# A change to a kernel

A Trainium2 kernel in raw Bass. Each change is traced through the code before it is run; then its result is given, and at the end why.

## The inputs

From the reference program:

~~~python
D_MODEL = 1024
BATCH = 1
SEQ = 256
DEPTH = 4
N_MIXERS = 3
ROPE_THETA = 500000.0
EPS = 1e-6
Q_BLOCK = 128
MASK_VALUE = -1e30
A_HEADS = 8
A_HEAD_DIM = D_MODEL // A_HEADS // 2
A_V_DIM = 2 * A_HEAD_DIM
A_ROT = A_HEAD_DIM // 4
B_HEADS = 16
B_Q_RANK = 384
B_KV_RANK = 256
B_NOPE = 64
B_ROPE = 32
B_V = 64
C_GROUPS = ((128, 1), (512, 4), (2048, 16))
C_HEADS = 16
C_HEAD_DIM = 64
C_ROT = C_HEAD_DIM // 4
C_BLOCK = 64
FFN_DIM = -(-8 * D_MODEL // (3 * 256)) * 256
N_A = (DEPTH + 2) // 3
N_B = (DEPTH + 1) // 3
N_C = DEPTH // 3
DEPTH_2 = 2
POOL_GROUPS = 4
POOL_GROUP_DIM = 64
POOL_WINDOWS = (2, 4, 8, 16)
D_POOL = POOL_GROUPS * POOL_GROUP_DIM
D_CONV = 256
CONV_WIDTH = 31
N_HEADS = 8
N_KV_HEADS = 2
HEAD_DIM = 64
D_ATTN = N_HEADS * HEAD_DIM
D_KV = N_KV_HEADS * HEAD_DIM
IDX_HEADS = 8
IDX_DIM = 64
TOPK_MAX = 256
ROPE_THETA_2 = 10000.0
N_BRANCH = 3
D_IN = sum(IN_SIZES)
D_FF = 2816
FFN_CONV_WIDTH = 3
LN_EPS = 1e-5
DEEPNORM_ALPHA = (2 * DEPTH_2) ** 0.25
def setup_inputs(seed=0):
    out = dict(first_inputs(seed))
    for name, value in second_inputs(seed + 1).items():
        if name != "x":
            out[name + "_2"] = value
    return out
def setup_inputs(seed=0):
    import zlib
    import numpy as np
    out = dict(_drawn_inputs(seed))
    spreads = {}
    factors = {'final_norm': 2.731,
     'a_subln': 2.762,
     'b_q_norm': 8.0,
     'b_kv_norm': 7.553,
     'b_in_2': 5.649,
     'conv_dw_b_2': 8.0,
     'conv_ln_g_2': 8.0,
     'conv_ln_b_2': 21.382,
     'ffn_dw_b_2': 6.285,
     'pool_scale_2': 4.004}
    for name, (base, spread) in spreads.items():
        noise = np.random.default_rng([zlib.crc32(name.encode()), seed]).standard_normal(out[name].shape)
        drawn = base * np.exp(spread * noise) if base else spread * noise
        out[name] = jnp.asarray(drawn.astype(out[name].dtype))
    for name, factor in factors.items():
        out[name] = (out[name] * factor).astype(out[name].dtype)
    return out
~~~

## The kernel

This version passes the check below. Parts that the changes do not touch are left out, as marked.

~~~python
import math
from contextlib import ExitStack
import numpy as np
import concourse.bass as bass
from concourse import mybir
F32 = mybir.dt.float32
F32R = mybir.dt.float32r
I32 = mybir.dt.int32
ALU = mybir.AluOpType
ACT = mybir.ActivationFunctionType
AX = mybir.AxisListType
P = 128
T = 256
NT = T // P
D = 1024
KT = D // P
# ... lines 17 to 24 left out
HD = 64
# ... lines 26 to 37 left out
SWAP_16 = [*range(16, 32), *range(16)]
# ... lines 39 to 58 left out
B_FIRST, B_WO = 6, 20
# ... lines 60 to 108 left out
        self.bank, self.free, self.done, self.step_done, self.step_free = bank, free, 0, 0, 0
class Unit:
    def __init__(self, index, loads, span=0, step_done=0):
        self.index, self.loads, self.slot = index, loads, index % SLOTS
# ... lines 113 to 117 left out
def build(nc, t, stages=99):
    with ExitStack() as ctx:
# ... lines 120 to 127 left out
        hT = sb("hT", [P, KT, T])
# ... lines 129 to 131 left out
        sq = sb("sq", [P, KT, T])
        pres = sb("pres", [P, 6 * T])
        rots = sb("rots", [P, 4 * T])
        tab = sb("tab", [P, 6, T])
# ... lines 136 to 158 left out
        with ExitStack() as area:
            Q = sb("Q", [P, 6144], where=area)
            K = sb("K", [P, 6144], where=area)
            V = sb("V", [P, 6144], where=area)
# ... lines 163 to 200 left out
        pre = [pres[:, 2 * T * i:2 * T * (i + 1)] for i in range(3)]
# ... lines 202 to 216 left out
        rawB = V[:, 4608:4608 + 3 * T].rearrange("p (m n) -> p m n", n=T)
        latB = hT[:, 0:2, :]
        tabB = hT[:, 4:6, :]
        kr = hT[:, 6, :]
# ... lines 221 to 280 left out
        gains_landed = {"sq": sem("gains_landed_sq"), "Z": sem("gains_landed_z")}
# ... lines 282 to 287 left out
        kr_ready = sem("kr_ready")
# ... lines 289 to 292 left out
        lat_squares = sem("lat_squares")
        lat_vars = sem("lat_vars")
        lat_std = sem("lat_std")
        lat_ready = sem("lat_ready")
# ... lines 297 to 405 left out
        def _(pe):
# ... lines 407 to 417 left out
            def close(ins, *what):
                n_done[0] += 1
                ins.then_inc(pe_done, 1)
                for w in what:
                    w.done = n_done[0]
# ... lines 423 to 437 left out
            def parts(u, width):
                return view(width)(w_hi[u.slot]), view(width)(w_lo[u.slot])
# ... lines 440 to 444 left out
            def tiles(outs, w, cols, src, k=KT, gate=None, halved=False):
                for j in range(k):
                    if halved and j == k // 2:
                        pe.wait_ge(lo_ready, 1)
                    if gate is not None:
                        pe.wait_ge(h_ready, gate + j + 1)
                    s = [x[:, j, :] for x in src]
                    for m, (o, c) in enumerate(zip(outs, cols)):
                        mm = product(o, [x[:, j, c:c + P] for x in w], s, j == 0 and m == 0, j == k - 1)
                return mm
            def halves(bank):
                return [banks[bank][:, 0:T], banks[bank][:, T:2 * T]]
# ... lines 457 to 507 left out
            def norm_sums():
# ... lines 509 to 513 left out
            def norm_spread():
# ... lines 515 to 610 left out
            def first_by_tokens(u, gate, at):
                w, held = parts(u, 256), []
                for tt in range(NT):
# ... lines 614 to 616 left out
                    for n, k in enumerate(SPLIT_TILES):
                        if n % 2 == 0:
                            pe.wait_ge(h_ready, gate + (KT * tt + n) // 2 + 1)
# ... lines 620 to 668 left out
            def wo(name, l, tag, bank0, src_items=None, src=h, between=None):
                base = None if src_items else count(h_ready, 4) - 4
                def ready(n, i):
# ... lines 672 to 681 left out
            def ffn(name_up, name_down, l, tag, in_tokens=None):
                gate = count(h_ready, KT) - KT
# ... lines 684 to 728 left out
                def ready(n, i):
# ... lines 730 to 736 left out
            def attn_a(i):
                l = i // 3
                gate = count(h_ready, KT) - KT
# ... lines 740 to 772 left out
                def turn_back(pair):
                    pe.wait_ge(head_scaled, count(head_scaled))
                    if pair and A_OUT_BANK[pair - 1] == A_OUT_BANK[pair]:
                        pe.wait_ge(h_ready, gate + KT + pair)
# ... lines 777 to 781 left out
                def between(t):
# ... lines 783 to 790 left out
                    if t == A_WO:
                        pe.wait_ge(h_ready, gate + KT + 2)
                for n, (kind, pair) in enumerate(A_UNITS):
                    u = next_unit(block_loads("a_w_qkv", l, 1024 * "qkv".index(kind) + 256 * pair))
                    w = parts(u, 256)
                    x = open_item(n % 2)
                    x.pre = n % 3
                    if n == 0:
                        close(tiles(halves(x.bank), w, (0, P), h, gate=gate, halved=i == 0), x, u)
                    for half in range(2):
                        if kind == "v":
                            mm = token_major(halves(x.bank)[half], w, slice(0, 256), half)
                        elif n:
                            mm = tiles([halves(x.bank)[half]], w, (half * P,), h)
                        if half and n:
                            close(mm, x, u)
                        if (n, half) == (1, 1):
                            norm_sums()
                        if (n, half) == (2, 0):
                            norm_spread()
# ... lines 811 to 818 left out
            def attn_b(i):
                gate = count(h_ready, KT) - KT
                rot0 = count(rot_ready, 8) - 8
                us, raw_items, xs = [], [], []
# ... lines 823 to 859 left out
                def between(t):
                    if t == B_STATS:
                        pe.wait_ge(lat_squares, count(lat_squares, 3))
                        stat.append(open_item(4, released=False))
                        stats(4, 0, sq, range(3))
                        close(stats(4, 2, sq, range(3, 5)), stat[0])
# ... lines 866 to 869 left out
                        close(spread(7, T, 2, rs_heads), stat[1])
                    if t in B_SCORES_AT:
                        scores(B_SCORES_AT[t])
                    for hd, bank in B_TURN_AT.get(t, ()):
                        turn(hd, bank)
                    if t in B_VALUES_AT:
                        values(B_VALUES_AT[t])
                wa = rows_of("b_w_a", 0)
                for n in range(3):
                    if n < 2:
                        u = next_unit(block_loads("b_w_a", 0, 256 * n))
                    else:
# ... lines 882 to 890 stand in the diff
                wq = rows_of("b_w_qb", 0)
                lat = (lat_hi, lat_lo)
                slot = B_FIRST
                lat0 = count(lat_ready, 5) - 5
                def next_item():
                    x = open_item(len(xs) % 3)
                    xs.append(x)
                    return x
                for kind, n in B_UNITS:
                    if kind == "q":
                        u = next_unit([(lambda s, z=z: s[:, 0:1152].rearrange("p (k n) -> p k n", n=384)[:, :, 192 * z:192 * z + 192],
                                        wq[:, :, n * 384 + 192 * z:n * 384 + 192 * z + 192]) for z in range(2)])
                        w = [x[:, 0:1152].rearrange("p (k n) -> p k n", n=384) for x in (w_hi[u.slot], w_lo[u.slot])]
                        pe.wait_ge(lat_ready, lat0 + 3)
                        for m in range(2):
                            x = next_item()
                            x.pre = 2 * n + m
# ... lines 908 to 914 left out
                            between(slot)
                            slot += 1
                    else:
                        u = next_unit(deep_loads("b_w_kvb", 0, 0, n * 1024))
                        w = parts(u, 1024)
                        pe.wait_ge(lat_ready, lat0 + 5)
                        for m in range(4):
                            x = next_item()
                            for hh in range(2):
                                col = (2 * m + hh) * P
                                for j in range(2):
                                    mm = product(halves(x.bank)[hh], [y[:, j, col:col + P] for y in w],
# ... lines 927 to 929 left out
                            if m % 2:
                                between(slot)
                                slot += 1
# ... lines 933 to 943 left out
                        between(slot)
                        slot += 1
                    us.append(u)
                for name, what in (("units", us), ("raw", raw_items), ("q", q_items), ("k", k_items), ("v", v_items), ("S", S),
# ... lines 948 to 955 left out
            def attn_c(i):
                gate = count(h_ready, KT) - KT
                rot0 = count(rot_ready, 8 * C_GROUPS) - 8 * C_GROUPS
                us, xs, vs = [], [], {}
                S, TT, O = {}, {}, []
# ... lines 961 to 1038 left out
            def mix(l):
                gate = count(h_ready, KT) - KT
# ... lines 1041 to 1234 left out
        def _(sp):
            sp.dma_start(xrows, t["x"][0].rearrange("(t p) n -> p t n", p=P)).then_inc(x_landed, 16)
            def load(u, loads):
                for dst, src in loads:
                    sp.dma_start(dst(raw[u.slot]), src).then_inc(landed[u.slot], 16)
# ... lines 1240 to 1247 left out
            while n < len(units):
                u = units[n]
                if n == SLOTS:
# ... lines 1251 to 1255 left out
                    for (a, b, col) in ((0, P, Z_V), (P, P + 8, Z_WI)):
                        sp.dma_start(brow[0:1, :, a:b], t["b_in_2"][:, col:col + b - a].unsqueeze(0)).then_inc(consts_landed, 16)
# ... lines 1258 to 1291 left out
        def _(pool):
# ... lines 1293 to 1301 left out
            def split_hidden():
                def step(j, at, n, i=None):
                    k = tiles_before + n + 1
                    pool.wait_ge(product_ready, k if i is None else i * 3 + k)
                    gp.tensor_copy(hid_hi[:, at], hT[:, j, :]).then_inc(hid_step, 1)
# ... lines 1307 to 1316 left out
            def add_squares():
                pool.wait_ge(squares_ready, added[0])
                pool.wait_ge(h_ready, added[1])
                gp.tensor_tensor(sq[:, 0:4, :], sq[:, 0:4, :], sq[:, 4:8, :], ALU.add).then_inc(squares_added, 1)
                pool.wait_ge(squares_added, added[2] + 1)
                gp.tensor_tensor(sq[:, 0:2, :], sq[:, 0:2, :], sq[:, 2:4, :], ALU.add).then_inc(squares_added, 1)
                added[2] += 2
            for kind, arg in phases():
# ... lines 1325 to 1333 left out
                if kind == "B":
                    seen_b += 1
                    pool.wait_ge(kr_ready, seen_b)
                    gp.tensor_copy(kT[64:96, 0:B_HEADS, :],
                                   kr[64:96, :].unsqueeze(1).to_broadcast([32, B_HEADS, T])).then_inc(kr_spread, 1)
# ... lines 1339 to 1373 left out
        def _(act):
            tally = {}
            fn = nc.scalar.activation
# ... lines 1377 to 1381 left out
            def freed(x):
                act.wait_ge(bank_free[x.bank], x.free)
            def free(ins, x):
                ins.then_inc(bank_free[x.bank], 1)
            def round_unit(slot, nth, i=None, step=0):
                act.wait_ge(landed[slot], 32 * nth if i is None else i * (32 * step) + 32 * nth)
                nc.scalar.copy(w_hi[slot][:], raw[slot][:]).then_inc(hi_ready, 1)
# ... lines 1389 to 1396 left out
            def refill(u, i=None):
                if i is None and u.index + SLOTS >= total[0]:
                    return
                done(u, i)
                round_unit(u.slot, u.index // SLOTS + 2, i, u.span // SLOTS)
# ... lines 1402 to 1426 left out
            def second():
                act.wait_ge(angles_ready, 2)
                fn(tabd[:, 1, :], red, ACT.Sin)
                fn(tabd[:, 0, :], scr, ACT.Sin, scale=-1.0, bias=eps[:, 2:3]).then_inc(sines_ready, 1)
            def rms(source, at, ordered):
                freed(items["start"][1])
                for j, x in enumerate(source):
                    freed(x)
                    for k in (2 * j, 2 * j + 1):
                        fn(ordered(h_hi[:, k, :], False), ordered(xT[:, k, :], True), ACT.Identity,
# ... lines 1437 to 1441 left out
                for j in range(4):
                    s = slice(2 * j, 2 * j + 2)
                    fn(ordered(sq[:, s, :], False), ordered(xT[:, s, :], True), ACT.Square).then_inc(squares_ready, 1)
                if late:
                    refill(late.pop())
                else:
                    round_unit(2, 1)
            def norm_deviation():
                deviation(items[norm[0]][0], ((0, 2, D),))
            def whole_deviation(x, n, e, out):
                done(x)
                free(fn(out, banks[x.bank][:, 0:T], ACT.Sqrt, scale=1.0 / n, bias=eps[:, e:e + 1]), x)
            def deviation(s, spans, e=0):
                done(s)
                for a, b, n in spans:
                    ins = fn(std[:, a:b], banks[s.bank][:, a:b], ACT.Sqrt, scale=1.0 / n, bias=eps[:, e:e + 1])
                free(ins, s)
            norm = [None]
            def pair_of(x):
                return banks[x.bank][:].rearrange("p (m n) -> p m n", m=2)
            def attn_a(i):
# ... lines 1463 to 1467 left out
                def evict(n):
# ... lines 1469 to 1471 left out
                    if kind == "v":
                        for tt in range(NT):
                            ins = fn(vA[:, tt, 256 * pair:256 * pair + 256], pair_of(x)[:, tt, :], ACT.Identity,
                                     scale=rs[:, tt:tt + 1], bias=eps[:, 3:4])
                        free(ins, x)
                    else:
                        before = [r for r, m in enumerate(rotations) if m < n and xs[m].pre == x.pre]
                        if before:
                            act.wait_ge(rot_ready, rotated + before[-1] + 1)
                        free(fn(pre[x.pre][:], banks[x.bank][:], ACT.Copy, scale=HD ** -0.5 if kind == "q" else 1.0), x)
                for t_ in range(A_WO + 8):
                    n, half = t_ // 2, t_ % 2
                    if t_ == 3:
                        norm_deviation()
# ... lines 1486 to 1495 left out
                    if t_ in A_SCORES_AT:
                        hd = A_SCORES_AT[t_]
                        for z, s in enumerate(S[hd]):
                            act.wait_ge(negmax_ready, count(negmax_ready))
                            for tt in range(NT):
                                k = 2 * z + tt
                                ins = fn(expoA[hd % 4][:, k * T:(k + 1) * T], banks[s.bank][:, tt * T:(tt + 1) * T], ACT.Exp,
# ... lines 1503 to 1505 left out
                    if t_ in A_SUMS_AT:
# ... lines 1507 to 1510 left out
                        fn(sq[:, 4:6, :], pair_of(O[g]), ACT.Square).then_inc(head_squares, 1)
                    if t_ in A_NORM_AT:
# ... lines 1513 to 1515 left out
                        fn(std_heads[:, c], std_heads[:, c], ACT.Sqrt, scale=1.0 / P, bias=eps[:, 0:1]).then_inc(head_std, 1)
                    if t_ in A_OUT_AT:
# ... lines 1518 to 1520 left out
                        fn(o_hi[:, 2 * g:2 * g + 2, :], pair_of(b), ACT.Identity, scale=subg[:, l:l + 1],
                           bias=eps[:, 3:4]).then_inc(hi_part, 1)
                    if half and n < len(A_UNITS):
                        refill(us[n])
                    elif half and n < len(A_UNITS) + 3:
                        refill(wo_units[n - len(A_UNITS)])
                late.append(wo_units[3])
            def attn_b(i):
                us, raw_items, q, k, v, S, TT, O, stat = (items[i, name] for name in ("units", "raw", "q", "k", "v", "S", "T", "O",
                                                                                     "stat"))
                wo_units = items[(i, "wo"), "units"][0]
                gain = ROW["b_q_norm"]
                rotated = count(rot_ready, 8) - 8
                def high_part(n, m):
                    j = gain + 2 * n + m
                    fn(lat_hi[:, 2 * n + m, :], pair_of(raw_items[n])[:, m, :], ACT.Identity, scale=pcol[:, j:j + 1],
# ... lines 1537 to 1546 stand in the diff
                high_part(1, 0)
                refill(us[1])
                done(raw_items[2])
                fn(sq[:, 4, :], pair_of(raw_items[2])[:, 0, :], ACT.Square).then_inc(lat_squares, 1)
                free(nc.scalar.copy(rawB[:, 1:3, :], pair_of(raw_items[2])), raw_items[2])
                refill(us[2])
                act.wait_ge(lat_vars, 1)
                fn(std_heads[:, 0:4], std_heads[:, 0:4], ACT.Sqrt, bias=eps[:, 0:1]).then_inc(lat_std, 1)
                count(rs_ready, 2)
                slot = B_FIRST
                def softmax(t_):
                    for hd, bank in B_TURN_AT.get(t_, ()):
                        if hd >= 4:
                            act.wait_ge(pe_done, TT[hd - 4].used)
                        done(TT[hd])
                        free(nc.scalar.copy(expoBT[hd % 4], banks[bank][:]), TT[hd])
                    if t_ in B_SCORES_AT:
                        pair = B_SCORES_AT[t_]
                        for e, s in enumerate(S[pair]):
                            hd = 2 * pair + e
                            act.wait_ge(negmax_ready, count(negmax_ready))
                            for tt in range(NT):
                                ins = fn(expoB[hd % 8][:, tt * T:(tt + 1) * T], banks[s.bank][:, tt * T:(tt + 1) * T], ACT.Exp,
                                         bias=negmax[hd % 4][:, tt:tt + 1], accum_out=esum[hd % 4][:, tt:tt + 1])
                            free(ins, s)
                    if t_ in B_VALUES_AT and B_VALUES_AT[t_] % 2:
                        g = B_VALUES_AT[t_] // 2
                        done(O[g])
                        nc.scalar.copy(h_hi[:, 2 * g:2 * g + 2, :], pair_of(O[g])).then_inc(hi_part, 1)
# ... lines 1576 to 1579 left out
                for n, (kind, m) in enumerate(B_UNITS):
                    if kind == "q":
                        for z in (2 * m, 2 * m + 1):
                            x = q[z]
                            done(x)
                            if z == 2:
                                act.wait_ge(kr_ready, 1)
                            if z >= 3:
                                act.wait_ge(rot_ready, rotated + z - 2)
                            free(fn(pre[z % 3][0:96, :], banks[x.bank][0:96, :], ACT.Copy,
# ... lines 1590 to 1594 left out
                            softmax(slot)
                            slot += 1
                            if z % 2:
                                refill(us[3 + n])
                    else:
                        for z in range(4 * m, 4 * m + 4):
                            evict_k(z)
                            if z % 2:
                                softmax(slot)
                                slot += 1
# ... lines 1605 to 1609 left out
                        softmax(slot)
                        slot += 1
                for t_ in range(B_WO, B_WO + 8):
                    softmax(t_)
# ... lines 1614 to 1616 left out
            def attn_c(i):
                us, xs = items[i, "units"], items[i, "x"]
                S, TT, O = items[i, "S"], items[i, "T"], items[i, "O"]
# ... lines 1620 to 1623 left out
                def evict(n):
# ... lines 1625 to 1627 left out
                    if kind == "v":
                        for tt in range(NT):
                            ins = fn(vC[:, quad % 2, tt, g, :], pair_of(x)[:, tt, :], ACT.Identity,
                                     scale=rs[:, tt:tt + 1], bias=eps[:, 3:4])
                        free(ins, x)
                    else:
                        before = [r for r, m in enumerate(rotations) if m < n and xs[m].pre == x.pre]
                        if before:
                            act.wait_ge(rot_ready, rotated + before[-1] + 1)
                        free(fn(pre[x.pre][:], banks[x.bank][:], ACT.Copy, scale=-HD ** -0.5 if kind == "q" else 1.0), x)
                for n in range(len(C_UNITS) + 4):
                    for half in range(2):
                        t_ = 2 * n + half
                        if t_ == 4:
                            norm_deviation()
# ... lines 1643 to 1653 left out
                        if t_ - 1 in C_SCORES_AT:
                            pair, tt = C_SCORES_AT[t_ - 1]
                            for e in range(2):
                                hd = 2 * pair + e
                                freed(S[pair, tt][e])
# ... lines 1659 to 1661 left out
                        if t_ in C_VALUES_AT and C_VALUES_AT[t_] % 2:
# ... lines 1663 to 1665 left out
                            nc.scalar.copy(out, pair_of(O[g]).rearrange("p m (c u) -> p m c u", c=4)).then_inc(hi_part, 1)
# ... lines 1667 to 1674 left out
            def ffn(tag, before):
                head, body, tail = items[tag, "up"]
                def step(j, n, u, x, i=None):
# ... lines 1678 to 1680 left out
                    fn(pre[j][:, 0:T], pre[j][:, 0:T], ACT.Silu).then_inc(gate_ready, 1)
# ... lines 1682 to 1694 left out
            def ln(tag, source, last):
# ... lines 1696 to 1715 left out
                def round_rows(tt):
                    for at, j in enumerate(SPLIT_TILES[::2]):
# ... lines 1718 to 1721 left out
                        else:
                            act.wait_ge(h_ready, items["gate", k] + 4 * tt + at - 1)
# ... lines 1724 to 1748 left out
            def mix(l):
# ... lines 1750 to 1758 left out
                def evict(kind):
# ... lines 1760 to 1771 left out
                    elif kind in M_TURNED:
# ... lines 1773 to 1775 left out
                        offset(lambda m: pre[x.pre][:, m * T:(m + 1) * T], x, (B_KI, B_QI, B_QI + 2, B_K, B_Q, B_Q + 2)[k],
                               tiles=2 if k else 1, scale=-HD ** -0.5 if kind in ("q0", "q1") else 1.0)
# ... lines 1778 to 1781 left out
                for t_ in range(2 * len(M_UNITS)):
# ... lines 1783 to 1792 left out
                    if M_CLN_AT.get(t_) == 1:
                        act.wait_ge(centred, count(centred))
                        fn(sq[:, 0:2, :], conv_y[:], ACT.Square).then_inc(squares_ready, 1)
# ... lines 1796 to 1805 left out
                    if M_VALUES_AT.get(t_, 0) % 2:
                        g = M_VALUES_AT[t_] // 2
                        done(O[g])
                        nc.scalar.copy(attn_hi[:, 2 * g:2 * g + 2, :], pair_of(O[g])).then_inc(hi_part, 1)
# ... lines 1810 to 1825 left out
                    if t_ == 43:
                        fn(gates[:, 8:16, :], gates[:, 8:16, :], ACT.Sigmoid).then_inc(gates_ready, 1)
                    if t_ == 44:
                        fn(gates[:, 16:22, :], gates[:, 16:22, :], ACT.Sigmoid).then_inc(gates_ready, 1)
                def round_part(m):
                    act.wait_ge(to_split, count(to_split))
                    nc.scalar.copy(h_hi[:, 2 * m:2 * m + 2, :], hT[:, 2 * m:2 * m + 2, :]).then_inc(hi_part, 1)
# ... lines 1833 to 1839 left out
            def ffn2(tag, l, before):
                head, body, tail = items[tag, "up"]
                w, b = ROW["ffn_dw_w_2"] + l * FCW * 44 + 2 * 44, ROW["ffn_dw_b_2"] + l * 44
                def step(n, j, u, x, i=None):
# ... lines 1844 to 1854 left out
                    fn(pre[j][:, 0:T], pre[j][:, 0:T], ACT.Silu).then_inc(gate_ready, 1)
# ... lines 1856 to 1865 left out
            for kind, arg in phases():
                if kind == "lambda":
                    act.wait_ge(lam_sums, 1)
                    fn(lame[:], lams[:], ACT.Exp).then_inc(lam_exps, 1)
# ... lines 1870 to 1888 left out
        def _(dve):
# ... lines 1890 to 1898 left out
            def freed(x, i=None):
                dve.wait_ge(bank_free[x.bank], x.free if i is None else i * x.step_free + x.free)
            def free(ins, x):
                ins.then_inc(bank_free[x.bank], 1)
            def link(ins, behind=0):
                steps[0] += 1
                ins.then_inc(dve_step, 1)
                if steps[0] > behind:
                    dve.wait_ge(dve_step, steps[0] - behind)
            def rest(slot, nth, i=None, step=0):
                dve.wait_ge(hi_ready, nth if i is None else i * step + nth)
                v_.tensor_tensor(w_lo[slot][:], raw[slot][:], w_hi[slot][:].bitcast(F32), ALU.subtract).then_inc(lo_ready, 1)
# ... lines 1911 to 1918 left out
            def add_squares():
                n = count(squares_added, 2) - 1
                dve.wait_ge(squares_ready, count(squares_ready, 4))
                v_.tensor_tensor(sq[:, 0:4, :], sq[:, 0:4, :], sq[:, 4:8, :], ALU.add).then_inc(squares_added, 1)
                dve.wait_ge(squares_added, n)
                v_.tensor_tensor(sq[:, 0:2, :], sq[:, 0:2, :], sq[:, 2:4, :], ALU.add).then_inc(squares_added, 1)
            def refill(u, i=None):
                if i is None and u.index + SLOTS >= total[0]:
                    return
                rest(u.slot, u.index + SLOTS + 1, i, u.span)
# ... lines 1929 to 1966 left out
            def lambdas():
                dve.wait_ge(lam_landed, 16 * 8)
                for n in range(2):
                    ins = v_.tensor_tensor(lamp[:, 2 * n:2 * n + 2, :], lamv[:, 4 * n:4 * n + 2, :],
# ... lines 1971 to 2050 left out
            def spread_out(dst, table=None):
                b = items[norm[0]][1]
                done(b)
                r = banks[b.bank][:, 0:T]
                if table is None:
                    free(v_.tensor_copy(dst, r), b)
                else:
                    free(v_.tensor_tensor(dst, table, r.unsqueeze(1).to_broadcast([P, 2, T]), ALU.mult), b)
                freed(b)
# ... lines 2060 to 2070 left out
            def rotate(n, x, r, dst, cos, sin, i=None, lo=0, hi=P, tiles=2, ready=rot_ready):
# ... lines 2072 to 2082 left out
                v_.tensor_tensor(dst, dst, r3, ALU.add).then_inc(ready, 1)
            def swap_rotate(x, dst, cos, sin, swap, lo=0, hi=P, tiles=2, ready=rot_ready):
                w = tiles * T
                freed(x)
                shape = [hi - lo, tiles, T]
                def wide(tb):
                    return tb[lo:hi, :].unsqueeze(1).to_broadcast(shape)
                swaps[0] += 1
                p, r = pre[x.pre][lo:hi, 0:w], rot[swaps[0] % 2][lo:hi, 0:w]
                p3, r3 = (a.rearrange("p (m n) -> p m n", m=tiles) for a in (p, r))
                v_.stream_shuffle(r, p, swap).then_inc(swapped, 1)
                v_.tensor_tensor(dst, p3, wide(cos), ALU.mult)
                dve.wait_ge(swapped, 2 * swaps[0] - 1)
                v_.tensor_tensor(r3, r3, wide(sin), ALU.mult).then_inc(swapped, 1)
                dve.wait_ge(swapped, 2 * swaps[0])
                v_.tensor_tensor(dst, dst, r3, ALU.add).then_inc(ready, 1)
            swaps = [0]
            def attn_a(i):
# ... lines 2101 to 2108 left out
                def difference(hd):
                    e = expoA[hd % 4]
                    rec = [erec[(2 * hd + z) % 4] for z in range(2)]
                    for z in range(2):
                        freed(S[hd][z])
                        link(v_.reciprocal(rec[z][:], esum[(2 * hd + z) % 4][:]))
                    link(v_.tensor_scalar(rec[1][:], rec[1][:], neglam[:, l:l + 1], None, ALU.mult))
# ... lines 2116 to 2118 left out
                    link(ins)
                    for tt in range(NT):
                        e0, e1 = e[:, tt * T:(tt + 1) * T], e[:, 512 + tt * T:512 + (tt + 1) * T]
                        ins = v_.scalar_tensor_tensor(e0, e1, rec[1][:, tt:tt + 1], e0, ALU.mult, ALU.add)
                    ins.then_inc(probs_ready, 1)
                def sums(g):
                    dve.wait_ge(head_squares, count(head_squares))
                    v_.tensor_reduce(std_heads[:, 4 * g:4 * g + 4], sq[:, 4:6, :].rearrange("p m (t n) -> p (m t) n", t=NT), AX.X,
                                     ALU.add).then_inc(head_sums, 1)
                def scale_out(g):
                    o = O[g]
                    b = banks[o.bank][:].rearrange("p (m n) -> p m n", n=P)
                    v_.tensor_tensor(scaled.rearrange("p (m n) -> p m n", n=P), b,
                                     rs_heads[:, 4 * g:4 * g + 4].unsqueeze(2).to_broadcast([P, 4, P]),
                                     ALU.mult).then_inc(head_scaled, 1)
                def split(g):
                    b = items[i, "out"][g]
                    dve.wait_ge(hi_part, count(hi_part))
                    hi, lo = o_hi[:, 2 * g:2 * g + 2, :], oA_lo[:, 2 * g:2 * g + 2, :]
                    v_.scalar_tensor_tensor(lo, banks[b.bank][:].rearrange("p (m n) -> p m n", m=2), subg[:, l:l + 1],
                                            hi.bitcast(F32), ALU.mult, ALU.subtract).then_inc(h_ready, 1)
                for t_ in range(A_WO + 8):
# ... lines 2141 to 2145 left out
                    if half == 0 and n:
                        if n == 2:
                            deviations()
                            spread_out(hT[:, 0:2, :], tab[:, 0:2, :])
                        for r in (0, 1) if n == 2 else (n - 1,):
                            if n > 1 and r < len(A_UNITS) and A_UNITS[r][0] != "v":
                                kind, pair = A_UNITS[r]
                                m = 2 * pair + (KT if kind == "k" else 0)
                                swap_rotate(xs[r], qT[:, m:m + 2, :], hT[:, 0, :], hT[:, 1, :], SWAP_8)
                    if t_ in A_SUMS_AT:
                        sums(A_SUMS_AT[t_])
                    if t_ in A_NORM_AT:
# ... lines 2158 to 2160 left out
                        link(v_.reciprocal(rs_heads[:, c], std_heads[:, c]))
# ... lines 2162 to 2170 left out
            def attn_b(i):
                us, raw_items, q, S, O, stat = (items[i, name] for name in ("units", "raw", "q", "S", "O", "stat"))
                wo_units = items[(i, "wo"), "units"][0]
                gain = ROW["b_q_norm"]
                def low_part(n, m, x):
                    j = 2 * n + m
                    if m == 0:
                        dve.wait_ge(hi_part, count(hi_part, 2 - n))
                    ins = v_.scalar_tensor_tensor(lat_lo[:, j, :], banks[x.bank][:, m * T:(m + 1) * T], pcol[:, gain + j:gain + j + 1],
                                                  lat_hi[:, j, :].bitcast(F32), ALU.mult, ALU.subtract)
                    ins.then_inc(lat_ready, 1)
# ... lines 2182 to 2186 left out
                def normalise(pair):
                    for e, s in enumerate(S[pair]):
                        hd = 2 * pair + e
                        freed(s)
                        link(v_.reciprocal(erec[hd % 4][:], esum[hd % 4][:]))
                        for tt in range(NT):
                            p = expoB[hd % 8][:, tt * T:(tt + 1) * T]
                            ins = v_.tensor_scalar(p, p, erec[hd % 4][:, tt:tt + 1], None, ALU.mult)
                        ins.then_inc(probs_ready, 1)
                def split(g):
                    dve.wait_ge(hi_part, count(hi_part))
                    free(v_.tensor_tensor(h_lo[:, 2 * g:2 * g + 2, :], banks[5][:].rearrange("p (m n) -> p m n", m=2),
# ... lines 2199 to 2210 stand in the diff
                v_.scalar_tensor_tensor(std_heads[:, 2:4], banks[s.bank][:, 2:4], 1.0 / B_KVR, rs_heads[:, 4:6], ALU.mult,
                                        ALU.mult).then_inc(lat_vars, 1)
                dve.wait_ge(lat_std, 1)
# ... lines 2214 to 2219 stand in the diff
                                            banks[b.bank][:, T:2 * T], ALU.mult, ALU.mult).then_inc(to_split, 1)
                free(v_.tensor_tensor(tabB, tab[:, 2:4, :], banks[b.bank][:, 0:T].unsqueeze(1).to_broadcast([P, 2, T]), ALU.mult), b)
                for j in (3, 4):
# ... lines 2223 to 2236 stand in the diff
                    if t_ in B_SCALE_AT:
# ... lines 2238 to 2258 stand in the diff
                source[:] = items[i, "wo"], None
            def attn_c(i):
                us, xs = items[i, "units"], items[i, "x"]
                S, TT, O = items[i, "S"], items[i, "T"], items[i, "O"]
                wo_units = items[(i, "wo"), "units"][0]
                def mask_scores(pair, tt):
                    for e, s in enumerate(S[pair, tt]):
                        hd = 2 * pair + e
                        if tt == 0 and hd >= 4:
                            for it in TT[hd - 4]:
                                done(it)
                        done(s)
# ... lines 2271 to 2273 left out
                def scale(hd):
                    link(v_.reciprocal(erec[hd % 4][:], esum[hd % 4][:]))
# ... lines 2276 to 2279 left out
                for n in range(len(C_UNITS) + 4):
                    for half in range(2):
                        t_ = 2 * n + half
                        if half == 0 and n:
# ... lines 2284 to 2286 left out
                            if n == 3:
                                spread_out(hT[:, 0:2, :], tab[:, 4:6, :])
                            for r in (0, 1, 2) if n == 3 else (n - 1,):
                                if n > 2 and r < len(C_UNITS) and C_UNITS[r][1] != "v":
                                    quad, kind, g = C_UNITS[r]
                                    dst = (qC if kind == "q" else kC)[:, quad % 2, g, :, :]
                                    swap_rotate(xs[r], dst, hT[:, 0, :], hT[:, 1, :], SWAP_8)
                        if t_ in C_SCORES_AT:
                            if t_ == min(C_SCORES_AT):
                                dve.wait_ge(cmask_landed, 16)
                                link(v_.tensor_scalar(cmask, cmask, -1.0, None, ALU.mult))
# ... lines 2298 to 2303 left out
                        if t_ in C_VALUES_AT and C_VALUES_AT[t_] % 2:
                            g = C_VALUES_AT[t_] // 2
                            dve.wait_ge(hi_part, count(hi_part))
                            hi, lo = (x[:, 2 * g:2 * g + 2, :].rearrange("p m (u c) -> p m c u", c=4) for x in (o_hi, o_lo))
                            src = banks[O[g].bank][:].rearrange("p (m c u) -> p m c u", m=2, c=4)
                            free(v_.tensor_tensor(lo, src, hi.bitcast(F32), ALU.subtract), O[g])
                late.append(wo_units[3])
                source[:] = items[i, "wo"], None
            def ffn(tag, before):
                head, body, tail = items[tag, "up"]
                g0 = count(gate_ready, FT) - FT
                def step(j, n, u, x, i=None):
                    done(x, i)
                    free(v_.tensor_tensor(pre[j].rearrange("p (m n) -> p m n", m=2),
                                          banks[x.bank][:].rearrange("p (m n) -> p m n", m=2),
                                          hT[:, 4, :].unsqueeze(1).to_broadcast([P, 2, T]), ALU.mult), x)
# ... lines 2320 to 2325 left out
                    v_.tensor_tensor(hT[:, j, :], pre[j][:, T:2 * T], pre[j][:, 0:T], ALU.mult).then_inc(product_ready, 1)
                refill(head[0][0])
                deviations()
                spread_out(hT[:, 4, :])
# ... lines 2330 to 2339 left out
            def ln(tag, last):
# ... lines 2341 to 2343 left out
                if folded:
                    where = "sq"
                    dve.wait_ge(gains_landed["sq"], 48)
# ... lines 2347 to 2349 left out
                else:
                    where = "sq"
                    dve.wait_ge(gains_landed["sq"], 48 + 16 * n)
                def scale_rows(tt):
# ... lines 2354 to 2358 left out
                    else:
                        xs = add_tokens(2 * tt), add_tokens(2 * tt + 1)
                        freed(xs[1])
# ... lines 2362 to 2406 left out
            def mix(l):
# ... lines 2408 to 2451 left out
                def convolve():
                    dve.wait_ge(glu_ready, l + 1)
                    cw, cb = ROW["conv_dw_w_2"] + l * CONV_W * 2, ROW["conv_dw_b_2"] + 2 * l
                    for j in range(CONV_W):
                        for m in range(2):
# ... lines 2457 to 2460 left out
                            else:
                                ins = v_.scalar_tensor_tensor(y, hh, wj, y, ALU.mult, ALU.add)
# ... lines 2463 to 2520 left out
                def merge(kind, m):
# ... lines 2522 to 2529 left out
                    if kind != "pool_out":
                        freed(x)
                        ins = v_.tensor_tensor(dst, dst, tmp, ALU.add)
# ... lines 2533 to 2536 left out
                def split(m):
                    dve.wait_ge(hi_part, count(hi_part))
                    s = slice(2 * m, 2 * m + 2)
                    v_.tensor_tensor(h_lo[:, s, :], hT[:, s, :], h_hi[:, s, :].bitcast(F32), ALU.subtract).then_inc(h_ready, 1)
# ... lines 2541 to 2599 left out
            def ffn2(tag, l, before):
# ... lines 2601 to 2605 left out
                def step(n, j, u, x, i=None):
# ... lines 2607 to 2617 left out
                    for m, tile in ((0, 0), (1, 22)):
# ... lines 2619 to 2621 left out
                        ins = v_.scalar_tensor_tensor(o[:, 2:], b[:, :T - 2], col(w + tile + n), o[:, 2:], ALU.mult, ALU.add)
                    free(ins, x)
                    refill(u, i)
                def make(j, n, i):
# ... lines 2626 to 2629 left out
                    v_.tensor_tensor(hT[:, j, :], pre[j][:, 0:T], pre[j][:, T:2 * T], ALU.mult).then_inc(product_ready, 1)
# ... lines 2631 to 2674 left out
def constants():
# ... lines 2676 to 2699 left out
    tab = np.stack([ca, sa, cb, sb_, ca[:, order], sa[:, order]], 1)
# ... lines 2701 to 2732 left out
~~~

## The check

Each version is built for the chip and then run in the instruction-level simulator with its race detector on. The run must end, and the outputs must be finite and agree with the reference within bounds. A version can fail by a data race, a semaphore race, a deadlock, NaN or inf, wrong values, a read of memory that it has not written, or a refusal by the build. The simulator fills memory that was never written with NaN and refuses most reads of bytes that still belong to an earlier tile.

## Change 1, to the kernel above

~~~diff
--- before.py
+++ after.py
@@ -882,9 +882,12 @@
                         u = next_unit([(lambda s: view(256)(s)[:, :, 0:P], wa[:, :, 512:640]),
                                        (lambda s: view(256)(s)[:, :, 192:224], wa[:, :, 640:672])])
                     raw_items.append(open_item(n, released=n == 2))
-                    close(tiles(halves(n), parts(u, 256), (0, P), h, gate=gate if n == 0 else None), raw_items[n], u)
-                    if n < 2:
-                        (norm_sums, norm_spread)[n]()
+                    if n == 0:
+                        close(tiles(halves(n), parts(u, 256), (0, P), h, gate=gate), raw_items[n], u)
+                    else:
+                        tiles([halves(n)[0]], parts(u, 256), (0,), h)
+                        (norm_sums, norm_spread)[n - 1]()
+                        close(tiles([halves(n)[1]], parts(u, 256), (P,), h), raw_items[n], u)
                     us.append(u)
                 probs0 = count(probs_ready, B_HEADS) - B_HEADS
                 q_items, k_items, v_items = [], [], []
@@ -1537,10 +1540,11 @@
                        bias=eps[:, 3:4]).then_inc(hi_part, 1)
                 done(raw_items[0])
                 high_part(0, 0)
-                norm_deviation()
-                fn(sq[:, 0:2, :], pair_of(raw_items[0]), ACT.Square).then_inc(lat_squares, 1)
                 high_part(0, 1)
                 refill(us[0])
+                norm_deviation()
+                act.wait_ge(lat_ready, 2)
+                fn(sq[:, 0:2, :], pair_of(raw_items[0]), ACT.Square).then_inc(lat_squares, 1)
                 done(raw_items[1])
                 fn(sq[:, 2:4, :], pair_of(raw_items[1]), ACT.Square).then_inc(lat_squares, 1)
                 nc.scalar.copy(rawB[:, 0, :], pair_of(raw_items[1])[:, 1, :])
@@ -2199,12 +2203,17 @@
                                           h_hi[:, 2 * g:2 * g + 2, :].bitcast(F32), ALU.subtract), O[g])
                 for m in range(2):
                     low_part(0, m, raw_items[0])
+                refill(us[0])
                 deviations()
-                refill(us[0])
+                low_part(1, 0, raw_items[1])
+                refill(us[1])
                 spread_out(hT[:, 7, :])
                 link(v_.tensor_tensor(rs_heads[:, 4:6], rs[:, 0:2], rs[:, 0:2], ALU.mult))
-                low_part(1, 0, raw_items[1])
-                refill(us[1])
+                freed(raw_items[2])
+                raw_items[2].pre = 2
+                link(v_.tensor_tensor(pre[2][64:96, 0:T], rawB[64:96, 2, :], hT[64:96, 7, :], ALU.mult))
+                swap_rotate(raw_items[2], kr[64:96, :].unsqueeze(1), tab[:, 2, :], tab[:, 3, :], SWAP_16, lo=64, hi=96, tiles=1,
+                            ready=kr_ready)
                 s, b = stat
                 done(s)
                 v_.scalar_tensor_tensor(std_heads[:, 0:2], banks[s.bank][:, 0:2], 1.0 / B_QR, rs_heads[:, 4:6], ALU.mult, ALU.mult)
@@ -2214,6 +2223,7 @@
                 link(v_.reciprocal(rs_heads[:, 0:4], std_heads[:, 0:4]))
                 v_.tensor_tensor(rs_heads[:, 0:4].rearrange("p (z n) -> p z n", z=2), rs_heads[:, 0:4].rearrange("p (z n) -> p z n", z=2),
                                  rs[:, 0:2].unsqueeze(1).to_broadcast([P, 2, 2]), ALU.mult).then_inc(rs_ready, 1)
+                refill(us[2])
                 done(b)
                 for j in (0, 1):
                     v_.scalar_tensor_tensor(latB[:, j, :], rawB[:, j, :], pcol[:, gain + 3 + j:gain + 4 + j],
@@ -2223,14 +2233,9 @@
                     dve.wait_ge(hi_part, count(hi_part))
                     v_.tensor_tensor(lat_lo[:, j, :], latB[:, j - 3, :], lat_hi[:, j, :].bitcast(F32),
                                      ALU.subtract).then_inc(lat_ready, 1)
-                freed(raw_items[2])
-                raw_items[2].pre = 2
-                link(v_.tensor_tensor(pre[2][64:96, 0:T], rawB[64:96, 2, :], hT[64:96, 7, :], ALU.mult))
-                swap_rotate(raw_items[2], kr[64:96, :].unsqueeze(1), tab[:, 2, :], tab[:, 3, :], SWAP_16, lo=64, hi=96, tiles=1,
-                            ready=kr_ready)
                 freed(b)
-                refill(us[2])
                 slot = B_FIRST
+                waiting = []
                 def softmax(t_):
                     if t_ in B_SCORES_AT:
                         maxima(B_SCORES_AT[t_])
@@ -2238,21 +2243,24 @@
                         normalise(B_SCALE_AT[t_])
                     if t_ in B_VALUES_AT and B_VALUES_AT[t_] % 2:
                         split(B_VALUES_AT[t_] // 2)
+                def softmax_and_refill(t_):
+                    softmax(t_)
+                    if waiting:
+                        refill(waiting.pop())
                 for n, (kind, m) in enumerate(B_UNITS):
                     if kind == "q":
                         for z in (2 * m, 2 * m + 1):
-                            softmax(slot)
+                            softmax_and_refill(slot)
                             slot += 1
                             q[z].pre = z % 3
                             swap_rotate(q[z], qT[0:96, 2 * z:2 * z + 2, :], tabB[:, 0, :], tabB[:, 1, :], SWAP_16, hi=96)
-                        refill(us[3 + n])
                     else:
                         for z in range(3):
-                            softmax(slot)
+                            softmax_and_refill(slot)
                             slot += 1
-                        refill(us[3 + n])
+                    waiting.append(us[3 + n])
                 for t_ in range(B_WO, B_WO + 8):
-                    softmax(t_)
+                    softmax_and_refill(t_)
                     if t_ % 2 and t_ < B_WO + 6:
                         refill(wo_units[(t_ - B_WO) // 2])
                 late.append(wo_units[3])
~~~

### Trace

1. The diff, hunk by hunk.
   - PE, `attn_b` raw loop: units 1 and 2 are computed as two half banks. `norm_sums` now falls inside unit 1 and `norm_spread` inside unit 2. Banks 0, 1, 2; `pe_done`.
   - ACT: `high_part(0, 1)` and `refill(us[0])` move before `norm_deviation()`. The square of raw item 0 moves last, behind a new `act.wait_ge(lat_ready, 2)`. Bank 0, `sq[:, 0:2]`.
   - DVE start: `refill(us[0])` moves before `deviations()`. `low_part(1, 0)` and `refill(us[1])` move before `spread_out`. The `kr` rotation moves before `done(s)`: `pre[2]`, `hT[:, 6]`, `kr_ready`.
   - DVE: `refill(us[2])` moves before `done(b)`.
   - DVE: the old `kr` block and the old refill go, and a list `waiting` appears.
   - DVE unit loop: each `refill(us[3 + n])` is delayed until after the softmax of the next slot.

2. PE halves. For n=1 the first call has outs `[halves(1)[0]]` and cols `(0,)`; the second has `[halves(1)[1]]` and `(P,)`. In `tiles` the start flag is `j == 0 and m == 0`, so both halves now start with it, where formerly only half 0 did. Does the second start destroy half 0? The Trainium skill's PSUM page says that `first_mm` clears written bits over the bank, not data. Half 0 has run all eight j by then, so nothing more accumulates into it. Half 1's first product writes its own columns and the following ones add there. The sums stay right.

3. Completion. The first half has no increment of its own. `close` sits on the last matmul of half 1, and the TensorE page says matmuls complete in program order, so `raw_items[1].done` covers both halves. `close` inside `norm_sums` takes an earlier number from `n_done`, and the unit takes its number at its own close, so the numbers stay consistent.

4. Bank clash in the split: raw item 2 is now opened before `norm_spread`. The body of `norm_spread` and its bank are left out. The printed uses show banks 0 to 2 for raw items and 4 and 7 for the stats. No printed line puts the norm items in bank 2, and nothing more can be concluded here.

5. ACT and DVE on bank 0. `low_part(0, 0)` waits for `count(hi_part, 2)`, both high parts. The old square was issued before `high_part(0, 1)`, hence before any DVE read. Now the DVE may read bank 0 right after `high_part(0, 1)`; could the square read the same bank then? ACT waits for `lat_ready` at 2. `low_part(0, 0)` and `low_part(0, 1)` each give one, and `low_part(1, 0)` gives the third. N_B is (4+1)//3 = 1, so this phase runs once and the absolute 2 is right. The wait separates the two readers.

6. Who protects bank 0 from `q[0]` while the late square reads it? Raw items 0 and 1 are not released. PE waits `lat_ready, lat0 + 3` before q products. The third increment is `low_part(1, 0)`, which waits for the third `hi_part`, from `high_part(1, 0)`. That follows the square of item 0 on ACT's strict FIFO, so the square has finished before PE overwrites the bank.

7. `sq[:, 0:2]` is also an operand of the norm sums. The square follows `norm_deviation()`, whose `done(s)` waits for PE's sums. That also covers the later squares in `sq[:, 2:4]` and `sq[:, 4]`. PE's stats wait for all three `lat_squares`, still three increments.

8. Cycle among the three engines at the start.
   - ACT: done(raw 0), two high parts, refill(us[0]), done(norm sums), `lat_ready` 2.
   - DVE: `hi_part` 2, two low parts, `hi_ready` for us[0], then the deviation.
   - PE: unit 0, half of unit 1, sums, rest of unit 1, half of unit 2, spread, rest of unit 2.

   ACT's `lat_ready` needs only DVE work before `refill(us[0])`. PE's spread needs DVE's `deviations()`, which needs ACT's `norm_deviation`, which needs PE's sums. `low_part(1, 0)` needs `close` of unit 1, which stands before the spread. `refill(us[1])` needs ACT's refill, which needs the same close. `spread_out` then waits for the spread. Unit 2 must be ready before its first half: `round_unit(2, 1)` shows a slot 2, so it does not reuse the slot of us[0]. The chain has no loop.

9. Does `deviations()` hide an older refill that now comes after us[0]? Its body is left out, but `ffn` calls `refill(head[0][0])` before `deviations()`, and in `attn_a` it is called only at n == 2. The printed DVE refills keep the order us[0], us[1], us[2], so the global `hi_ready` and `lo_ready` counts match the same units. The `hi_part` waits also keep the order 2, 1, then one each.

10. Early `kr`. `freed(raw_items[2])` waits for ACT's copy into `rawB[:, 1:3, :]`. ACT reaches it after `refill(us[1])` and done(raw 2), none of which waits for `lat_vars`. So `rawB[64:96, 2]` is written before the multiplication. `hT[64:96, 7]` was written by `spread_out`, which ends in `freed(b)` after its own increment. `link` orders the product before the shuffle. Inputs and output keep partitions 64 to 96, as in the old block.

11. Storage for early `kr`. `pre[2]` goes to ACT again only at z == 2, behind `act.wait_ge(kr_ready, 1)`. `kr` is `hT[:, 6]`, apart from `latB` 0:2, `tabB` 4:6 and row 7. Rotation buffers alternate by `swaps[0]`, and the `kr` rotation still precedes every q rotation. Pool now writes `kT[64:96]` earlier, but `kr_ready` follows `spread_out`, hence PE's norm work of this layer, after the preceding layer's readers. Any further alias of `kT` lies in omitted lines.

12. The `rs_heads[:, 4:6]` product is still completed by `link` before the `std_heads` operations read it. `raw_items[1]` bank reads by ACT precede `high_part(1, 0)` as before. `refill(us[2])` after `rs_ready` waits on ACT's `refill(us[2])`, issued before ACT's `lat_vars` wait, and it no longer waits for `done(b)`, so it only comes sooner.

13. Delayed refills. Slots run 6 to 19: 4 q units of 2 and 2 kv units of 3 make 14, and `B_WO` is 20. First trip, n=0: slots 6 and 7 find the list empty, then us[3] is appended. Unit 1's first slot runs its softmax, then pops us[3]; in a kv unit likewise, and the other slots pop nothing. After n=5 us[8] is appended and popped at t=20. At t=21 comes `wo_units[0]`, then 23 and 25. The order is kept, and the list never holds two.

14. Can the delay starve PE? With three slots us[3] supplies us[6]. The softmax before its pop needs PE no further than the first slot of us[4], and us[4] and us[5] come from us[1] and us[2], already refilled. Last case: us[8] supplies the third wo unit, while slot 20 lies in the first. More slots only loosen this. In the other direction ACT's refill of us[3] stands at z=1, and ACT's next rotation wait, at z=3, needs only `q[0]`. ACT's refill of us[6] needs the raw buffer that the rest for us[6] releases, a much earlier DVE refill. A late `w_lo` write is harmless, since `hi_ready` already implies that PE is done with the unit.

15. Weighing. No fault was found. The riskiest new access is the late square of bank 0: its left side closes with `act.wait_ge(lat_ready, 2)` and its right side with PE's wait at `lat0 + 3`. What remains uncertain is the unseen bank choice of the norm items and the aliases of `kT`. The forecast is a pass.

Verdict before the run: it passes the check (chance of passing: 87 in 100).

### Result

The version passed the check. It also gave the right result on a Trainium2 chip.

## Why change 1 passed

A near version failed with a data race:

~~~text
PsumBankConflict: PSUM bank conflict (core 0): Activation READ(bank0) and the earlier DVE READ(bank0) both use PSUM bank 0, partitions 0-31, and nothing orders them: the earlier instruction is DVE instruction #281 and engine Activation is only synchronized with DVE instructions through #278.
[cut]
~~~

From that version to this one:

~~~diff
--- before.py
+++ after.py
@@ -1544,4 +1544,5 @@
                 refill(us[0])
                 norm_deviation()
+                act.wait_ge(lat_ready, 2)
                 fn(sq[:, 0:2, :], pair_of(raw_items[0]), ACT.Square).then_inc(lat_squares, 1)
                 done(raw_items[1])
@@ -2205,8 +2206,8 @@
                 refill(us[0])
                 deviations()
-                link(v_.tensor_tensor(rs_heads[:, 4:6], rs[:, 0:2], rs[:, 0:2], ALU.mult))
                 low_part(1, 0, raw_items[1])
                 refill(us[1])
                 spread_out(hT[:, 7, :])
+                link(v_.tensor_tensor(rs_heads[:, 4:6], rs[:, 0:2], rs[:, 0:2], ALU.mult))
                 freed(raw_items[2])
                 raw_items[2].pre = 2
~~~

The easiest break was in bank 0. The change moves ACT's square of `pair_of(raw_items[0])` behind `high_part(0, 1)`, so DVE's `low_part(0, 0)` and `low_part(0, 1)`, released by two `hi_part` increments, could read the same bank meanwhile. In the earlier kernel the square was issued before `high_part(0, 1)`, whose increment DVE needed, so it came first.

`act.wait_ge(lat_ready, 2)` now holds the square until both low parts have finished. The near version lacks that wait, and its message names an Activation READ and a DVE READ of bank 0, partitions 0-31, with Activation synchronized only through #278 and the DVE read at #281. That pair is likely this square and one of the two low parts. The near version's other difference only moves the `rs_heads[:, 4:6]` product and adds no wait between ACT and DVE.

The deciding rule comes from the message, and the Trainium skill's PSUM page agrees: two different engines on one bank and quadrant collide, reads against reads included.

On the far side, PE overwrites bank 0 only after `pe.wait_ge(lat_ready, lat0 + 3)`. The third increment is `low_part(1, 0)`, which waits for `high_part(1, 0)`, later than the square on ACT's queue. The simulator pass and the correct chip run are both reported for this version; no chip run of the near version is reported.

The trace in hindsight. Step 5 decided it: it asked whether DVE may read bank 0 beside the late square, and closed that with the wait at 2; step 6 closed PE's overwrite. Recounted: two low parts before the wait and a third at `lat0 + 3`; slots 6 to 19 are 8 + 6 = 14; the last delayed refill pops at 20, with wo refills at 21, 23 and 25. Step 4 rested on the left-out bank choice of `norm_spread`, step 9 on the left-out body of `deviations()`, step 11 on left-out aliases of `kT`, and step 14 on the left-out `SLOTS` and score tables. The pass settles those doubts for this program in the simulator, and the chip result was right as well.

To carry over. When a PSUM read moves past the increment that releases another engine onto the same bank, look for a new wait that counts all of that engine's reads of the bank, even if both sides only read, and then for what holds off the next PE write there.
